# A change to a kernel

A Trainium2 kernel in raw Bass. Each change is traced through the code before it is run; then its result is given, and at the end why.

## The inputs

From the reference program:

~~~python
D_MODEL = 1024
BATCH = 1
SEQ = 256
DEPTH = 1
HQ_A = 8
HKV_A = 2
DH_A = 64
WINDOW = 128
BLOCK_A = 128
H_B = 4
DK_B = 128
DV_B = 256
GK_RANK = 16
GATE_NORMALIZER = 16.0
CHUNK_B = 64
SUB_B = 16
D_FF = 2816
CONV_W = 3
EPS = 1e-6
QA_W = HQ_A * DH_A
KVA_W = HKV_A * DH_A
QKB_W = H_B * DK_B
VB_W = H_B * DV_B
SPLITS = (QA_W, KVA_W, KVA_W, QKB_W, QKB_W, VB_W, VB_W, GK_RANK, D_MODEL, D_MODEL)
IN_W = QA_W + 2 * KVA_W + 2 * QKB_W + 2 * VB_W + GK_RANK + 2 * D_MODEL
DEPTH_2 = 2
N_EVEN = (DEPTH_2 + 1) // 2
N_ODD = DEPTH_2 // 2
POOL_WINDOWS = (2, 4, 8, 16)
POOL_GROUPS = len(POOL_WINDOWS)
POOL_GROUP_DIM = D_MODEL // POOL_GROUPS
SSM_EXPAND = 2
SSM_D_INNER = SSM_EXPAND * D_MODEL
SSM_HEAD_DIM = 64
SSM_N_HEADS = SSM_D_INNER // SSM_HEAD_DIM
SSM_N_GROUPS = 8
SSM_HEADS_PER_GROUP = SSM_N_HEADS // SSM_N_GROUPS
SSM_D_STATE = 128
SSM_CONV = 4
SSM_CHUNK = 128
SSM_BC_DIM = SSM_N_GROUPS * SSM_D_STATE
SSM_CONV_DIM = SSM_D_INNER + 2 * SSM_BC_DIM
N_EXPERTS = 8
def setup_inputs(seed=0):
    out = dict(first_inputs(seed))
    for name, value in second_inputs(seed + 1).items():
        if name != "x":
            out[name + "_2"] = value
    return out
def setup_inputs(seed=0):
    import zlib
    import numpy as np
    out = dict(_drawn_inputs(seed))
    spreads = {}
    factors = {'q_norm_g': 2.897, 'k_norm_g': 3.176, 'sinks': 9.761, 'conv_b': 2.866}
    for name, (base, spread) in spreads.items():
        noise = np.random.default_rng([zlib.crc32(name.encode()), seed]).standard_normal(out[name].shape)
        drawn = base * np.exp(spread * noise) if base else spread * noise
        out[name] = jnp.asarray(drawn.astype(out[name].dtype))
    for name, factor in factors.items():
        out[name] = (out[name] * factor).astype(out[name].dtype)
    return out
~~~

## The kernel

This version passes the check below. Parts that the changes do not touch are left out, as marked.

~~~python
import concourse.bass as bass
from concourse import mybir
from contextlib import ExitStack
F32 = mybir.dt.float32
F32R = mybir.dt.float32r
BF16 = mybir.dt.bfloat16
I32 = mybir.dt.int32
ALU = mybir.AluOpType
ACT = mybir.ActivationFunctionType
AX = mybir.AxisListType
P = 128
S = 256
T = S // P
D = 1024
DC = D // P
EPS, SSM_EPS = 1e-6, 1e-5
QA, KVA, QKB, VB, GKR = 512, 128, 512, 1024, 16
DH, HKV, GQ = 64, 2, 4
HB, DKB, DVB = 4, 128, 256
# ... lines 20 to 24 left out
C_GA = C_GK + GKR
# ... lines 26 to 30 left out
DI, BC, NH, NG, HPG, HD = 2048, 1024, 32, 8, 4, 64
# ... lines 32 to 36 left out
UC = 2048
RAW, SPL = 6, 3
WB = 512
# ... lines 40 to 46 left out
UNIT = schedule()
# ... lines 48 to 64 left out
def block_kernel(nc, I, out, stop="all"):
    ctx = ExitStack()
    with ctx:
        def sb(name, shape, dt=F32):
            return ctx.enter_context(nc.sbuf_tensor(name, shape, dt))
        def sem(name):
            return ctx.enter_context(nc.semaphore(name))
# ... lines 72 to 86 left out
        raw = sb("raw", [P, RAW, UC])
        w_hi = sb("w_hi", [P, SPL, UC], F32R)
        w_lo = sb("w_lo", [P, SPL, UC], F32R)
        a0_hi = sb("a0_hi", [P, DC, S], F32R)
        a0_lo = sb("a0_lo", [P, DC, S], F32R)
        A1_AT = 212960
        a1_hi = nc.alloc_sbuf_tensor_at("a1_hi", [P, DC, S], F32R, offset=A1_AT)
        a1_lo = nc.alloc_sbuf_tensor_at("a1_lo", [P, DC, S], F32R, offset=A1_AT + 4 * DC * S)
        gla = nc.alloc_sbuf_tensor_at("gla", [P, 4, T, HB, P], F32, offset=A1_AT)
        x = sb("x_res", [P, T, D])
        arena = sb("arena", [P, 15496])
        vec = sb("vec", [P, 3 * P])
        cst = sb("cst", [P, 7 * P + 1])
        lmask = sb("lmask", [P, 7, P], BF16)
        rowv = sb("rowv", [P, 8 + 3 * NH])
        stat = sb("stat", [P, 64])
        sm = sb("sm", [P, 9, T * NH])
# ... lines 104 to 109 stand in the diff
        h_lo = nc.alloc_sbuf_tensor_at("h_lo", [P, T, D], F32R, offset=ARENA_AT + 4 * 11808)
        ident, upper, lower, ones = (cst[:, k * P:(k + 1) * P] for k in range(4))
        amask = cst[:, 4 * P:6 * P]
        iota_row, iota_col = cst[:, 6 * P:7 * P], cst[:, 7 * P:7 * P + 1]
        wgk = sm[0:GKR, 0:8, :].rearrange("p a b -> p (a b)")
        sinks, dt_bias, a_log, d_skip = rowv[:, 0:8], rowv[:, 8:40], rowv[:, 40:72], rowv[:, 72:104]
        ss, sd, rstd = stat[:, 0:2], stat[:, 2:4], stat[:, 4:6]
        def region(at, *dims):
# ... lines 118 to 130 left out
        TMP = 11808
        z = region(0, T, IN_W)
        h = region(TMP, T, D)
        junk = region(TMP + T * D, D)
        vrow = region(TMP + 3072, 3, P)
        ps = [ctx.enter_context(nc.psum_tensor(f"ps{b}", [P, 512], F32)) for b in range(8)]
        raw_full = [sem(f"raw_full{k}") for k in range(RAW)]
        hi_done, lo_done, unit_used = sem("hi_done"), sem("lo_done"), sem("unit_used")
        s_vrow, s_rowv, s_small = sem("s_vrow"), sem("s_rowv"), sem("s_small")
        s_const, s_out = sem("s_const"), sem("s_out")
        s_vecT, s_vec = sem("s_vecT"), sem("s_vec")
        s_mixrow, s_x = sem("s_mixrow"), [sem(f"s_x{t}") for t in range(T)]
# ... lines 143 to 149 stand in the diff
                self.eng, self.sem, self.n, self.base, self.per = eng, sem(name), 0, rounds, per
            def link(self, ins):
                self.n += 1
                ins.then_inc(self.sem, 1)
                self.eng.wait_ge(self.sem, self.base * self.per + self.n)
            def again(self, rounds, per):
                self.n, self.base, self.per = 0, rounds, per
            def close(self):
                assert self.n == self.per, (self.n, self.per)
        block = ctx.enter_context(nc.Block())
        PHASES = ["mix", "ffn0", "pool", "ffn1", "ssd", "all"]
        level = PHASES.index(stop)
        UPD = {"mix": 4, "ffn0": 8, "pool": 12, "ffn1": 16, "ssd": 20}
        def used(u, rounds=0):
            return RAW * rounds + u + 1
# ... lines 165 to 170 left out
        LAST = [UNIT["ffn0"], UNIT["pool"], UNIT["ffn1"], UNIT["dt"], UNIT["moe"], UNIT["moe"] + 1000][level]
        def split_hi(act, u, rounds=0):
# ... lines 173 to 175 left out
            if u >= SPL:
                act.wait_ge(unit_used, RAW * rounds + u - SPL + 1)
            for part in (slice(0, UC // 2), slice(UC // 2, UC)):
                nc.scalar.activation(w_hi[:, u % SPL, part], raw[:, u % RAW, part], ACT.Copy).then_inc(hi_done, 1)
        def split_lo(dve, u, rounds=0):
            if u >= LAST:
                return
            for n, part in enumerate((slice(0, UC // 2), slice(UC // 2, UC))):
                dve.wait_ge(hi_done, 2 * RAW * rounds + 2 * u + n + 1)
                last = nc.vector.tensor_tensor(w_lo[:, u % SPL, part], raw[:, u % RAW, part],
                                               w_hi[:, u % SPL, part].bitcast(F32), ALU.subtract)
            last.then_inc(lo_done, 1)
        def mm3(o, lh, ll, rh, rl, start, stop):
            nc.tensor.matmul(o, lh, rh, start=start, stop=False, skip_group_check=True)
            nc.tensor.matmul(o, lh, rl, start=False, stop=False, skip_group_check=True)
            return nc.tensor.matmul(o, ll, rh, start=False, stop=stop, skip_group_check=True)
        def mm_rows(pe, u, banks, rounds=0, n=WB, halves=(0, 1), turn=None, middle=None):
            for half in halves:
                pe.wait_ge(lo_done, RAW * rounds + u + half + 1)
                slot = (u + half) % SPL
                for k in range(4):
# ... lines 197 to 199 left out
                    for t in range(T):
                        cols = slice(k * n, (k + 1) * n)
                        last = mm3(banks[t][:, 0:n], a0_hi[:, kc, t * P:(t + 1) * P], a0_lo[:, kc, t * P:(t + 1) * P],
                                   w_hi[:, slot, cols], w_lo[:, slot, cols], kc == 0, kc == DC - 1)
                    if middle and k == 1:
                        middle()
                last.then_inc(unit_used, 1)
        def mm_cols(pe, u, outs, rounds=0, n=WB, turn=None, middle=None):
            for half in range(2):
# ... lines 209 to 211 left out
                slot = (u + half) % SPL
                for k in range(4):
# ... lines 214 to 216 left out
                    for f in range(n // P):
                        cols = slice(k * n + f * P, k * n + (f + 1) * P)
                        last = mm3(outs[f], w_hi[:, slot, cols], w_lo[:, slot, cols], a0_hi[:, kc, :], a0_lo[:, kc, :],
                                   kc == 0 and f % 2 == 0, kc == DC - 1)
                last.then_inc(unit_used, 1)
        def mm_down(pe, u, src_hi, src_lo, banks, first, last_one, rounds=0, tiles=T, nk=2, second_tile=None):
            pe.wait_ge(lo_done, RAW * rounds + u + 1)
            slot = u % SPL
            for k in range(nk):
                for t in range(tiles):
                    if second_tile and k == 0 and t == 1:
                        second_tile()
                    lh, ll = src_hi[:, k, t * P:(t + 1) * P], src_lo[:, k, t * P:(t + 1) * P]
                    for half in range(2):
                        cols = slice(k * D + half * 512, k * D + (half + 1) * 512)
                        mm = mm3(banks[2 * t + half][:, :], lh, ll, w_hi[:, slot, cols], w_lo[:, slot, cols],
                                 first and k == 0, last_one and k == nk - 1)
            mm.then_inc(unit_used, 1)
# ... lines 235 to 257 stand in the diff
                    act.wait_ge(x_new, 4 * n - 2 + 2 * t + (1 if name == "ffn1" and t == 0 else 0))
                chain.link(nc.scalar.activation(junk, x[:, t, :], ACT.Square, accum_out=ss[:, t:t + 1]))
                nc.scalar.activation(sd[:, t:t + 1], ss[:, t:t + 1], ACT.Sqrt, scale=1.0 / D, bias=EPS).then_inc(sq_sum, 1)
        def norm_dve(dve, name, chain):
            n = NORMS.index(name)
            for t in range(T):
                dve.wait_ge(sq_sum, T * (n + (1 if name in ("moe", "final") else 0)) + t + 1)
                chain.link(nc.vector.reciprocal(rstd[:, t:t + 1], sd[:, t:t + 1]))
                if name == "moe":
# ... lines 267 to 272 stand in the diff
        Y_BANKS = (0, 2, 1, 3)
        def turn_at(name, c):
            at = (c // 4 % 2) * S
            bank = Y_BANKS[c % 4] if name == "y" else TURN_BANK[name] + c % 4
# ... lines 277 to 288 stand in the diff
                    if q:
                        pe.wait_ge(turn_lo, 2 * TURN[name] + 8 * (q - 1) + b + 5)
                    for c in (8 * q + b, 8 * q + b + 4):
                        for t in range(T):
                            last = nc.tensor.transpose(turn_at(name, c)[:, t * P:(t + 1) * P], src[:, t, c * P:(c + 1) * P],
                                                       ident)
                    last.then_inc(turned, 1)
        def turn_act(act, name, dst_hi, chunks, bank=0):
            for b in range(chunks // 2):
                act.wait_ge(turned, TURN[name] + b + 1)
                nc.scalar.activation(dst_hi(2 * b, 2), ps[bank + b][:, :].rearrange("p (c s) -> p c s", c=2),
                                     ACT.Copy).then_inc(turn_hi, 2)
        def turn_gain_act(act, name, dst_hi, chunks, gain, first=0):
            for c in range(first, chunks):
                if c % 8 < 4:
                    act.wait_ge(turned, TURN[name] + 4 * (c // 8) + c % 4 + 1)
# ... lines 305 to 307 left out
                nc.scalar.activation(dst_hi(c, 1), turn_at(name, c), ACT.Copy, scale=vec[:, g:g + 1]).then_inc(turn_hi, 1)
        def turn_dve(dve, name, dst_hi, dst_lo, chunks, bank=0):
# ... lines 310 to 313 left out
        def turn_gain_dve(dve, name, dst_hi, dst_lo, chunks, gain, first=0):
            for c in range(first, chunks):
                dve.wait_ge(turn_hi, 2 * TURN[name] + c + 1)
                g = gain(c)
                nc.vector.scalar_tensor_tensor(dst_lo(c, 1), turn_at(name, c), vec[:, g:g + 1], dst_hi(c, 1).bitcast(F32),
# ... lines 319 to 356 left out
        p_band, p_inv, p_tmp, p_scale = region(3072, 4, 3 * P), region(4608, 4, P), region(5120, 4 * WB), region(8192, D)
# ... lines 358 to 391 left out
        at_ss, at_sd, at_n, at_T, at_c = (sem("at_" + k) for k in ("ss", "sd", "n", "T", "c"))
        at_sc, at_m, at_e, at_pt, at_pc, at_o, at_y = (sem("at_" + k) for k in ("sc", "m", "e", "pt", "pc", "o", "y"))
        gl_T, gl_c, gl_g, gl_y, gl_l, gl_b = (sem("gl_" + k) for k in ("T", "c", "g", "y", "l", "b"))
        gl_d, gl_e, gl_p, gl_a, gl_m = (sem("gl_" + k) for k in ("d", "e", "p", "a", "m"))
        gl_i, gl_x, gl_k, gl_kT, gl_kc, gl_s, gl_sc, gl_o, gl_ss, gl_sd, gl_r, gl_on, gl_yb = (
            sem("gl_" + k) for k in ("i", "x", "k", "kT", "kc", "s", "sc", "o", "ss", "sd", "r", "on", "yb"))
        br_g, br_a, br_m = sem("br_g"), sem("br_a"), sem("br_m")
        f_one, f_tap, f_conv, f_silu, f_mult, f_hi, f_lo, f_vec = (
            sem("f_" + k) for k in ("one", "tap", "conv", "silu", "mult", "hi", "lo", "vec"))
        pl_band, pl_ready = sem("pl_band"), sem("pl_ready")
        pl_scaled, pl_half = sem("pl_scaled"), sem("pl_half")
        fin_done = sem("fin_done")
        sd_raw, sd_T, st_gate, sy_rstd = sem("sd_raw"), sem("sd_T"), sem("st_gate"), sem("sy_rstd")
        sd_y, sd_l, sd_dta, sd_acs, sd_te, sd_ex = (sem("sd_" + k) for k in ("y", "l", "dta", "acs", "te", "ex"))
        c_vec, c_tap, c_one, c_two, c_conv, c_silu = (sem("c_" + k) for k in ("vec", "tap", "one", "two", "conv", "silu"))
        xt_ps, xt_act, xt_dve, zs_done = sem("xt_ps"), sem("xt_act"), sem("xt_dve"), sem("zs_done")
        st_skip, st_xd, st_seg, st_ex, st_cb, st_w, st_y, st_s, st_sc, st_acc = (
            sem("st_" + k) for k in ("skip", "xd", "seg", "ex", "cb", "w", "y", "s", "sc", "acc"))
        sy_gated, sy_done = sem("sy_gated"), sem("sy_done")
        r_T, r_h, r_hd, r_w, r_sel, r_first, r_lg, r_m, r_e, r_g, r_rank, r_tab, r_diag, r_bc = (
            sem("r_" + k) for k in ("T", "h", "hd", "w", "sel", "first", "lg", "m", "e", "g", "rank", "tab", "diag", "bc"))
        m_pk, m_gather, m_ahi, m_alo, m_silu, m_mult, m_tr, m_phi, m_plo, m_y_done, m_scat = (
            sem("m_" + k) for k in ("p", "gather", "ahi", "alo", "silu", "mult", "tr", "phi", "plo", "y", "scat"))
        m_yhi, m_gates, m_half = sem("m_yhi"), sem("m_gates"), sem("m_half")
        up_tail = sem("up_tail")
        m_rows, m_rowc, m_hhi, m_hlo = sem("m_rows"), sem("m_rowc"), sem("m_hhi"), sem("m_hlo")
        pool_in, s_moe_g = sem("pool_in"), sem("s_moe_g")
        @block.gpsimd
        def _(pool):
            n = [0]
            def link(ins):
                n[0] += 1
                ins.then_inc(s_const, 1)
                pool.wait_ge(s_const, n[0])
# ... lines 426 to 462 left out
            if level >= PHASES.index("pool"):
                pool.wait_ge(x_new, UPD["mix"])
# ... lines 465 to 479 left out
                pool.dma_start(p_scale, I["pool_scale_2"].to_broadcast([P, D])).then_inc(pool_in, 16)
# ... lines 481 to 500 left out
            if level >= PHASES.index("all"):
                pool.wait_ge(sq_sum, 12)
                pool.dma_start(moe_g, I["moe_norm_w_2"].to_broadcast([P, D])).then_inc(s_moe_g, 16)
                pool.wait_ge(x_new, UPD["ssd"])
                pool.dma_start(fin_w, I["final_norm_w_2"].unsqueeze(0).to_broadcast([P, D])).then_inc(pool_in, 16)
# ... lines 506 to 516 left out
                with pool.Fori(0, n_tasks) as i:
                    L.again(i, 3)
                    pool.wait_ge(x_new, 4 * i + UPD["ssd"])
# ... lines 520 to 538 left out
        def _(sp):
# ... lines 540 to 653 left out
            if level < 5:
                sp.wait_ge(x_new, 4 * (level + 1))
# ... lines 656 to 662 left out
        def _(act):
# ... lines 664 to 677 left out
            def at_copy_turned():
                act.wait_ge(at_T, 1)
                for c in range(5):
                    g = V_QG if c < 4 else V_KG
                    last = nc.scalar.activation(at_qkT[:, c, :], ps[4 + c // 2][:, (c % 2) * S:(c % 2 + 1) * S], ACT.Copy,
                                                scale=vec[:, g:g + 1])
                last.then_inc(at_c, 1)
            def at_exp(step):
# ... lines 686 to 688 left out
                for c in range(4):
                    s = at_s[step][:, c * w:(c + 1) * w]
                    last = nc.scalar.activation(s, s, ACT.Exp, bias=at_neg[step][:, c:c + 1],
                                                accum_out=at_sum[step][:, c:c + 1])
# ... lines 693 to 710 left out
            def gl_log():
# ... lines 712 to 714 left out
                nc.scalar.activation(g_qe, g_qe, ACT.Ln, bias=1.0).then_inc(gl_l, 1)
            def gl_exp(n):
                act.wait_ge(gl_d, n + 1)
                nc.scalar.activation(g_f[n % 4], g_f[n % 4], ACT.Exp, scale=1.0 / GATE_NORM).then_inc(gl_e, 1)
            def gl_exp_ends():
                act.wait_ge(gl_i, 1)
                nc.scalar.activation(g_kd, g_kd, ACT.Exp, scale=1.0 / GATE_NORM)
                nc.scalar.activation(g_qs, g_b[:, 1], ACT.Exp, scale=1.0 / GATE_NORM).then_inc(gl_x, 1)
# ... lines 723 to 731 left out
            def gl_squares(t):
# ... lines 733 to 738 left out
                nc.scalar.activation(stat[:, 28 + 4 * t:32 + 4 * t], stat[:, 8 + 4 * t:12 + 4 * t], ACT.Sqrt,
                                     scale=1.0 / DVB, bias=EPS).then_inc(gl_sd, 1)
            for w in range(24):
# ... lines 742 to 746 left out
                if w == 4:
                    act.wait_ge(s_vec, 2)
                    act.wait_ge(at_ss, 1)
                    nc.scalar.activation(stat[:, 28:48], stat[:, 8:28], ACT.Sqrt, scale=1.0 / DH, bias=EPS).then_inc(at_sd, 1)
# ... lines 751 to 788 left out
                if w % 2:
                    i = w // 2
                    cols = block_cols(i)
                    act.wait_ge(unit_used, used(u0 + w))
# ... lines 793 to 800 left out
            nc.scalar.activation(z[:, :, C_GA:C_GA + D], z[:, :, C_GA:C_GA + D], ACT.Sigmoid).then_inc(br_g, 1)
            for u in range(4, 6):
                split_hi(act, u0 + u)
            nc.scalar.activation(z[:, :, C_GB:C_GB + D], z[:, :, C_GB:C_GB + D], ACT.Sigmoid).then_inc(br_g, 1)
# ... lines 805 to 808 left out
            def ffn(f):
# ... lines 810 to 812 left out
                def first_tap(i, nf=4):
                    for fc in range(nf):
                        last = nc.scalar.activation(f_acc[:, fc, :], ps[fc // 2][:, (fc % 2) * S:(fc % 2 + 1) * S],
                                                    ACT.Identity, scale=taps[:, 2, fc:fc + 1],
                                                    bias=taps[:, 4, fc:fc + 1])
                        if fc % 2 == 1:
                            last.then_inc(f_tap, 1)
                def step(us, rounds, gate_unit, i, nf=4, dst=0, hi=True):
                    split_hi(act, us[0], rounds)
                    split_hi(act, us[1], rounds)
                    act.wait_ge(unit_used, used(gate_unit, rounds))
# ... lines 824 to 856 left out
            if level >= 4:
                D0, X0, Z0, O0 = UNIT["dt"], UNIT["xbc"], UNIT["z"], UNIT["sout"]
# ... lines 859 to 867 left out
                nc.scalar.activation(lg2, lg2, ACT.Ln, bias=1.0).then_inc(sd_l, 1)
                def conv_block(b, rounds, blk, chunk):
                    split_hi(act, X0 + 2 * b + 3, rounds)
                    act.wait_ge(unit_used, used(X0 + 2 * b + 1, rounds))
                    act.wait_ge(c_vec, blk + 1)
                    for fc in range(4):
                        last = nc.scalar.activation(c_acc[:, fc, :], ps[2 * (b % 3) + fc // 2][:, (fc % 2) * S:(fc % 2 + 1) * S],
                                                    ACT.Identity, scale=taps[:, 3, fc:fc + 1],
                                                    bias=taps[:, 4, fc:fc + 1])
# ... lines 877 to 893 left out
                def z_out(b):
                    act.wait_ge(unit_used, used(Z0 + 2 * b + 1))
# ... lines 896 to 898 left out
                def decays(k):
# ... lines 900 to 903 left out
                    for r in range(HPG):
                        hd = t * NH + HPG * g + r
                        last = nc.scalar.activation(s_ex[k % 3][:, r, :], ps[k % 2][:, r * P:(r + 1) * P], ACT.Relu,
                                                    scale=-1.0, bias=acs[:, hd:hd + 1])
                    C.link(last)
                    nc.scalar.activation(s_ex[k % 3], s_ex[k % 3], ACT.Exp, scale=-1.0).then_inc(st_ex, 1)
# ... lines 910 to 915 left out
                split_hi(act, O0 + 1)
                z_out(3)
                for k in range(2 * NG):
# ... lines 919 to 924 left out
                    if k == 4:
                        split_hi(act, O0 + 2)
                turn_gain_act(act, "y", chunks_two(a0_hi, a1_hi), DC, lambda c: V_GN + c)
                split_hi(act, O0 + 3)
                split_hi(act, O0 + 4)
                turn_gain_act(act, "y", chunks_two(a0_hi, a1_hi), 2 * DC, lambda c: V_GN + c, DC)
                split_hi(act, O0 + 5)
                sqrt_table(act)
                for t in range(T):
                    C.link(nc.scalar.activation(ssd_junk, xs[:, t, :], ACT.Square, accum_out=ss[:, t:t + 1]))
                nc.scalar.activation(sd, ss, ACT.Sqrt, scale=1.0 / DI, bias=SSM_EPS).then_inc(sq_sum, T)
                for u in range(6, 10):
                    split_hi(act, O0 + u)
            if level >= 5:
# ... lines 939 to 947 stand in the diff
                act.wait_ge(r_m, 1)
                nc.scalar.activation(m_rt[:, 20, 0:T], m_rt[:, 20, 0:T], ACT.Exp).then_inc(r_e, 1)
                split_hi(act, M0 + 2)
                def slots_by_row():
                    act.wait_ge(r_bc, 1)
                    for k in range(2):
                        last = nc.scalar.activation(m_bc[:, 2 * k:2 * k + 2, :],
                                                    ps[k][:, :].rearrange("p (a s) -> p a s", a=2), ACT.Copy)
# ... lines 956 to 971 left out
                def gate_up_hi(n, rows=None):
                    split_hi(act, M0, n)
                    split_hi(act, M0 + 1, n)
                    act.wait_ge(unit_used, RAW * n + M0)
# ... lines 976 to 980 left out
                def task_hi(i, more):
# ... lines 982 to 997 left out
                    for k in range(2):
                        if k == 0:
                            act.wait_ge(m_half, i + 1)
                        else:
                            act.wait_ge(unit_used, RAW * n + (M0 + 6))
                        nc.scalar.activation(y_hi[:, 4 * k:4 * k + 4, :], ps[4 + k][:, :].rearrange("p (c s) -> p c s", c=4),
                                             ACT.Copy, scale=m_gate).then_inc(m_yhi, 1)
                def first_silu(n, first=False):
# ... lines 1006 to 1008 left out
                    act.wait_ge(unit_used, used(M0 + 1, n))
# ... lines 1010 to 1023 left out
                for t in range(T):
                    act.wait_ge(x_new, 4 * n_last + (UPD["ssd"] + 3 + t))
                    C.link(nc.scalar.activation(junk, x[:, t, :], ACT.Square, accum_out=ss[:, t:t + 1]))
                    nc.scalar.activation(sd[:, t:t + 1], ss[:, t:t + 1], ACT.Sqrt, scale=1.0 / D, bias=EPS).then_inc(sq_sum, 1)
        @block.vector
        def _(dve):
# ... lines 1030 to 1096 left out
            def gl_diag(t):
                dve.wait_ge(gl_a, t + 1)
                nc.vector.tensor_tensor(g_acc[:, t], ps[7][:, :].rearrange("p (h i) -> p h i", h=HB),
                                        bcast(ident, 1, HB), ALU.mult).then_inc(gl_m, 1)
# ... lines 1101 to 1123 left out
            for w in range(24):
# ... lines 1125 to 1168 left out
                if w % 2:
                    i = w // 2
                    cols = block_cols(i)
                    dve.wait_ge(unit_used, used(u0 + w))
                    nc.vector.tensor_copy(z[:, 1, cols], ps[2 * (i % 2) + 1][:, 0:cols.stop - cols.start]).then_inc(z_dve, 1)
                if w == 23:
                    gl_norm(1)
            turn_gain_dve(dve, "yb", chunks_of(a0_hi), chunks_of(a0_lo), DC, lambda c: V_G2 + c % 2)
# ... lines 1177 to 1180 left out
            dve.wait_ge(unit_used, used(u0 + 1))
            for t in range(T):
                for half in range(2):
                    cols = slice(C_GA + half * 512, C_GA + (half + 1) * 512)
                    last = nc.vector.tensor_tensor(merged[:, t, half * 512:(half + 1) * 512], ps[2 * t + half][:, :],
                                                   z[:, t, cols], ALU.mult)
# ... lines 1187 to 1191 left out
            for t in range(T):
                if t == 0:
                    dve.wait_ge(tile_done, 1)
                else:
                    dve.wait_ge(unit_used, used(UNIT["wb"] + 3))
                for half in range(2):
                    at = slice(half * 512, (half + 1) * 512)
                    gb = z[:, t, C_GB + half * 512:C_GB + (half + 1) * 512]
                    C.link(nc.vector.tensor_tensor(gb, ps[4 + 2 * t + half][:, :], gb, ALU.mult))
                    nc.vector.tensor_tensor(merged[:, t, at], merged[:, t, at], gb, ALU.add).then_inc(br_m, 1)
# ... lines 1202 to 1218 stand in the diff
                for g in range(4):
                    last = nc.vector.tensor_scalar(p_inv[:, g, :], iota_row, 1.0, float(2 << g), ALU.add, ALU.min)
                C.link(last)
                C.link(nc.vector.reciprocal(p_inv, p_inv))
                C.link(nc.vector.tensor_tensor(p_band[:, :, 0:P], p_band[:, :, 0:P], p_inv, ALU.mult))
                nc.vector.tensor_tensor(p_band[:, :, 0:P], p_band[:, :, 0:P], bcast(ident, 1, 4),
                                        ALU.subtract).then_inc(pl_ready, 1)
            def ffn(f):
                u0 = UNIT[f"ffn{f}"]
                norm_dve(dve, f"ffn{f}", C)
                turn_gain_dve(dve, f"ffn{f}", chunks_of(a0_hi), chunks_of(a0_lo), DC,
                         lambda c: (V_FFN if f == 0 else V_DENSE) + c)
                def step(us, rounds, up_unit, i, nf=4, dst=0):
# ... lines 1232 to 1257 left out
                    dve.wait_ge(unit_used, used(up_unit, rounds))
# ... lines 1259 to 1269 left out
                    step([u0 + 6 + k for k in range(6)], i, u0 + 9, i + 1)
                step([u0 + 30, u0 + 31], 0, u0 + 29, 5, 2, 4)
                for u in range(32, 35):
                    if u0 + u == UNIT["pool"]:
                        weights = raw[:, UNIT["pool"] % RAW, :].rearrange("p (g k n) -> p g k n", g=4, k=2)
                        dve.wait_ge(pool_in, 16)
                        dve.wait_ge(raw_full[UNIT["pool"] % RAW], 16 * (UNIT["pool"] // RAW + 1))
                        nc.vector.tensor_tensor(weights, weights,
# ... lines 1278 to 1284 stand in the diff
                norm_dve(dve, "pool", C)
                turn_gain_dve(dve, "pooled", chunks_of(a1_hi), chunks_of(a1_lo), DC, lambda c: V_POOL + c)
                split_lo(dve, UNIT["ffn1"] + 1)
                for half in range(2):
                    for t in range(T):
                        if half == 0:
                            dve.wait_ge(pl_half, t + 1)
                        elif t == 0:
                            dve.wait_ge(tile_done, 4)
                        else:
                            dve.wait_ge(unit_used, used(UNIT["pool"]))
                        at = slice(half * 512, (half + 1) * 512)
                        nc.vector.tensor_tensor(x[:, t, at], x[:, t, at], ps[4 + 2 * t + half][:, :],
                                                ALU.add).then_inc(x_new, 1)
            if level >= 3:
                ffn(1)
            if level >= 4:
                D0, X0, Z0, O0 = UNIT["dt"], UNIT["xbc"], UNIT["z"], UNIT["sout"]
                norm_dve(dve, "ssd", C)
                turn_gain_dve(dve, "ssd", chunks_of(a0_hi), chunks_of(a0_lo), DC, lambda c: V_SSD + c)
                dve.wait_ge(unit_used, used(D0))
# ... lines 1306 to 1321 left out
                def conv_block(b, rounds, blk):
                    split_lo(dve, X0 + 2 * b + 3, rounds)
                    dve.wait_ge(c_vec, blk + 1)
                    for tap, done in ((2, c_one), (1, c_two), (0, c_conv)):
# ... lines 1326 to 1334 left out
                        last.then_inc(done, 1)
                        if tap:
                            dve.wait_ge(done, blk + 1)
# ... lines 1338 to 1384 left out
                split_lo(dve, O0 + 1)
                dve.wait_ge(zs_done, 4)
                for k in range(2 * NG):
# ... lines 1388 to 1390 left out
                    if k == 4:
                        split_lo(dve, O0 + 2)
                turn_gain_dve(dve, "y", chunks_two(a0_hi, a1_hi), chunks_two(a0_lo, a1_lo), DC, lambda c: V_GN + c)
                split_lo(dve, O0 + 3)
                split_lo(dve, O0 + 4)
                turn_gain_dve(dve, "y", chunks_two(a0_hi, a1_hi), chunks_two(a0_lo, a1_lo), 2 * DC, lambda c: V_GN + c, DC)
                for u in range(5, 10):
                    split_lo(dve, O0 + u)
                nc.vector.tensor_tensor(wr[:, :, :], wr[:, :, :], bcast(vec[:, V_MOE:V_MOE + DC], 2, NE), ALU.mult).then_inc(r_w, 1)
                dve.wait_ge(sq_sum, 12)
# ... lines 1401 to 1411 stand in the diff
            if level >= 5:
                M0 = UNIT["moe"]
                def norm_tile(t):
                    dve.wait_ge(sq_sum, T * (NORMS.index("moe") + 1) + t + 1)
                    dve.wait_ge(s_moe_g, 16)
                    C.link(nc.vector.reciprocal(rstd[:, t:t + 1], sd[:, t:t + 1]))
                    nc.vector.scalar_tensor_tensor(h[:, t, :], x[:, t, :], rstd[:, t:t + 1], moe_g, ALU.mult,
                                                   ALU.mult).then_inc(h_ready, 1)
# ... lines 1420 to 1437 left out
                dve.wait_ge(sq_sum, T * (NORMS.index("moe") + 1) + T)
                C.link(nc.vector.reciprocal(rstd[:, 1:2], sd[:, 1:2]))
                dve.wait_ge(r_lg, 1)
                for t in range(T):
                    last = nc.vector.tensor_scalar(lg[:, t], ps[4][:, t * NE:(t + 1) * NE], rstd[:, t:t + 1], None, ALU.mult)
# ... lines 1443 to 1454 left out
                nc.vector.scalar_tensor_tensor(h[:, 1, :], x[:, 1, :], rstd[:, 1:2], moe_g, ALU.mult,
                                               ALU.mult).then_inc(h_ready, 1)
# ... lines 1457 to 1511 left out
                def product(n, up_used):
                    dve.wait_ge(m_silu, n + 1)
                    dve.wait_ge(unit_used, up_used)
# ... lines 1515 to 1549 left out
                def scatter_add(i):
                    for half in range(2):
                        for t in range(T):
                            dve.wait_ge(m_scat, 4 * i + 2 * half + t + 1)
                            at = slice(half * 512, (half + 1) * 512)
                            nc.vector.tensor_tensor(x[:, t, at], x[:, t, at], ps[SCAT[2 * t + half]][:, :],
                                                    ALU.add).then_inc(x_new, 1)
# ... lines 1557 to 1574 left out
                for t in range(T):
                    dve.wait_ge(sq_sum, T * (NORMS.index("final") + 1) + t + 1)
# ... lines 1577 to 1580 left out
        def _(pe):
            pe.wait_ge(s_const, 4)
            pe.wait_ge(s_mixrow, 16)
            nc.tensor.transpose(ps[7][:, 0:8], vrow[0:8, 0, :], ident[0:8, 0:8]).then_inc(s_vecT, 1)
            def turn_vectors():
# ... lines 1586 to 1590 left out
                nc.tensor.transpose(ps[7][:, 2 * P:3 * P], vrow[:, 2, :], ident).then_inc(s_vecT, 1)
# ... lines 1592 to 1679 left out
            def ya_turn():
                pe.wait_ge(at_y, 2)
                for b in range(2):
# ... lines 1683 to 1686 left out
                    last.then_inc(turned, 1)
# ... lines 1688 to 1768 left out
            for w in range(24):
                i = w // 2
                cols = block_cols(i)
# ... lines 1772 to 1793 left out
            for t in range(T):
                for half in range(2):
                    pe.wait_ge(br_m, 2 * t + half + 1)
                    for b in (2 * half, 2 * half + 1):
# ... lines 1798 to 1800 left out
                        if t == T - 1:
                            last.then_inc(turned, 1)
# ... lines 1803 to 1811 left out
            def ffn(f):
                u0 = UNIT[f"ffn{f}"]
                turn_norm_pe(pe, f"ffn{f}", turned)
# ... lines 1815 to 1837 left out
                pe.wait_ge(f_lo, 6 * f + 6)
                mm_down_last(pe, u0 + 32, a1_hi[:, 4:6], a1_lo[:, 4:6], ps[4:8])
            if level >= 1:
                ffn(0)
            if level >= 2:
                pe.wait_ge(pl_ready, 1)
                pe.wait_ge(h_ready, T * NORMS.index("pool") + 1)
                for b in range(4):
# ... lines 1846 to 1857 stand in the diff
                                   (2, 1, None), (3, 1, unit_used)):
                    pe.wait_ge(turn_lo, 2 * TURN["pooled"] + 2 * g + 2)
                    for k in range(2):
                        c = 2 * g + k
                        cols = slice(c * 256, (c + 1) * 256)
                        last = mm3(ps[4 + 2 * t + g // 2][:, (g % 2) * 256:(g % 2 + 1) * 256],
                                   a1_hi[:, c, t * P:(t + 1) * P], a1_lo[:, c, t * P:(t + 1) * P],
                                   w_hi[:, u % SPL, cols], w_lo[:, u % SPL, cols], k == 0, k == 1)
                    if done is not None:
                        last.then_inc(done, 1)
            if level >= 3:
                ffn(1)
            if level >= 4:
                D0, X0, Z0, O0 = UNIT["dt"], UNIT["xbc"], UNIT["z"], UNIT["sout"]
                turn_norm_pe(pe, "ssd", turned)
                pe.wait_ge(lo_done, D0 + 1)
                for kc in range(DC):
                    pe.wait_ge(turn_lo, 2 * TURN["ssd"] + kc + 1)
                    cols = slice(kc * NH, (kc + 1) * NH)
                    last = mm3(ps[6][0:NH, 0:S], w_hi[:, D0 % SPL, cols], w_lo[:, D0 % SPL, cols], a0_hi[:, kc, :],
                               a0_lo[:, kc, :], kc == 0, kc == DC - 1)
                last.then_inc(unit_used, 1)
                def turn_dt():
                    pe.wait_ge(sd_raw, 1)
                    for t in range(T):
                        last = nc.tensor.transpose(ps[6][:, S + t * NH:S + (t + 1) * NH], dt_raw[0:NH, t * P:(t + 1) * P],
                                                   ident[0:NH, 0:NH])
# ... lines 1885 to 1950 left out
                for k in range(2 * NG):
# ... lines 1952 to 1959 left out
                    if k == 2 * NG - 2:
                        pe.wait_ge(st_gate, 8)
                        turn_gain_pe(pe, "y", xs, 2 * DC, (0,), (0, 1))
                turn_gain_pe(pe, "y", xs, 2 * DC, (0,), (2, 3))
                pe.wait_ge(st_acc, 2 * NG)
                for k in range(8):
                    if k == 2:
                        pe.wait_ge(st_gate, 2 * NG)
                        turn_gain_pe(pe, "y", xs, 2 * DC, (1,))
                    pe.wait_ge(turn_lo, 2 * (TURN["y"] + k + 1))
                    hi, lo = (a0_hi, a0_lo) if k < 4 else (a1_hi, a1_lo)
                    at = slice(2 * (k % 4), 2 * (k % 4) + 2)
                    if k < 7:
                        mm_down(pe, O0 + k, hi[:, at], lo[:, at], ps[4:8], k == 0, False)
                    else:
                        mm_down_last(pe, O0 + k, hi[:, at], lo[:, at], ps[4:8])
# ... lines 1976 to 1983 stand in the diff
                        last.then_inc(r_T, 1)
                pe.wait_ge(r_w, 1)
                for t in range(T):
                    for c in range(DC):
                        if c % 4 == 0:
                            pe.wait_ge(r_h if c // 4 == t else r_hd, t + 1)
                        last = nc.tensor.matmul(ps[4][:, t * NE:(t + 1) * NE], m_xT[:, c, t * P:(t + 1) * P], wr[:, c, :],
                                                start=(c == 0), stop=(c == DC - 1), skip_group_check=True)
# ... lines 1992 to 1994 left out
                nc.tensor.matmul(ps[5][:, 0:2 * NE], upper, sel[:, 0:2 * NE], start=True, stop=True, skip_group_check=True)
                nc.tensor.matmul(ps[5][:, NE:2 * NE], ones, sel[:, 0:NE], start=False, stop=True,
                                 skip_group_check=True).then_inc(r_first, 1)
# ... lines 1998 to 2007 left out
                def gather(i):
                    pe.wait_ge(m_pk, i + 1)
                    for c in range(DC):
# ... lines 2011 to 2016 left out
                def gather_rows(i):
                    pe.wait_ge(m_pk, i + 2)
                    pe.wait_ge(m_hlo, T)
                    for half in range(2):
                        for t in range(T):
                            cols = slice(512 * half, 512 * (half + 1))
# ... lines 2023 to 2033 left out
                def project(u, bank, rounds, tokens=None):
                    for half in range(2):
# ... lines 2036 to 2038 left out
                        slot = (M0 + u + half) % SPL
                        for k in range(4):
                            kc = 4 * half + k
                            cols = slice(k * WB, (k + 1) * WB)
                            last = mm3(bank[:, :], a0_hi[:, kc, 0:P], a0_lo[:, kc, 0:P], w_hi[:, slot, cols],
                                       w_lo[:, slot, cols], kc == 0, kc == DC - 1)
                        last.then_inc(unit_used, 1)
# ... lines 2046 to 2050 left out
                def down_by_half(u, src_hi, src_lo, rounds):
                    pe.wait_ge(lo_done, RAW * rounds + u + 1)
                    slot = u % SPL
                    for half in range(2):
                        for k in range(2):
                            cols = slice(k * D + half * 512, k * D + (half + 1) * 512)
                            mm = mm3(ps[4 + half][:, :], src_hi[:, k, 0:P], src_lo[:, k, 0:P], w_hi[:, slot, cols],
                                     w_lo[:, slot, cols], False, k == 1)
                        mm.then_inc(unit_used if half else m_half, 1)
# ... lines 2060 to 2074 left out
                def task(i, more):
                    pe.wait_ge(x_new, 4 * i + UPD["ssd"])
# ... lines 2077 to 2093 left out
                def scatter(i):
                    pe.wait_ge(m_pk, i + 2)
                    for half in range(2):
                        pe.wait_ge(m_y_done, 2 * i + half + 1)
                        for t in range(T):
                            cols = slice(4 * half, 4 * half + 4)
# ... lines 2100 to 2104 left out
                pe.wait_ge(h_ready, T * NORMS.index("moe") + T)
# ... lines 2106 to 2141 left out
~~~

## The check

Each version is built for the chip and then run in the instruction-level simulator with its race detector on. The run must end, and the outputs must be finite and agree with the reference within bounds. A version can fail by a data race, a semaphore race, a deadlock, NaN or inf, wrong values, a read of memory that it has not written, or a refusal by the build. The simulator fills memory that was never written with NaN and refuses most reads of bytes that still belong to an earlier tile.

## Change 1, to the kernel above

~~~diff
--- before.py
+++ after.py
@@ -104,6 +104,7 @@
         taps = sb("taps", [P, SCONV + 1, 4])
         wr = sb("wr", [P, DC, NE])
         tasks = sb("tasks", [1, 16], I32)
+        ss_half = sb("ss_half", [P, 1])[:, 0:1]
         ARENA_AT = 139392
         h_hi = nc.alloc_sbuf_tensor_at("h_hi", [P, T, D], F32R, offset=ARENA_AT)
         m_pr = nc.alloc_sbuf_tensor_at("m_pr", [P, T, P], F32R, offset=ARENA_AT + 4 * T * D)
@@ -143,7 +144,7 @@
         x_new, sq_sum, h_ready = sem("x_new"), sem("sq_sum"), sem("h_ready")
         turned, turn_hi, turn_lo = sem("turned"), sem("turn_hi"), sem("turn_lo")
         z_act, z_dve = sem("z_act"), sem("z_dve")
-        tile_done = sem("tile_done")
+        tile_done, half_done, h_half = sem("tile_done"), sem("half_done"), sem("h_half")
         N_CONST = 10 + 4 * 7
         class Chain:
             def __init__(self, eng, name, rounds=0, per=0):
@@ -235,23 +236,34 @@
         def mm_down_last(pe, u, src_hi, src_lo, banks, nk=2):
             pe.wait_ge(lo_done, u + 1)
             slot = u % SPL
-            for t in range(T):
-                for k in range(nk):
-                    lh, ll = src_hi[:, k, t * P:(t + 1) * P], src_lo[:, k, t * P:(t + 1) * P]
-                    for half in range(2):
-                        cols = slice(k * D + half * 512, k * D + (half + 1) * 512)
-                        mm = mm3(banks[2 * t + half][:, :], lh, ll, w_hi[:, slot, cols], w_lo[:, slot, cols],
-                                 False, k == nk - 1)
-                mm.then_inc(unit_used if t else tile_done, 1)
+            for t, parts, done in ((0, [(k, half) for k in range(nk) for half in range(2)], tile_done),
+                                   (1, [(k, 0) for k in range(nk)], half_done),
+                                   (1, [(k, 1) for k in range(nk)], unit_used)):
+                for k, half in parts:
+                    cols = slice(k * D + half * 512, k * D + (half + 1) * 512)
+                    mm = mm3(banks[2 * t + half][:, :], src_hi[:, k, t * P:(t + 1) * P], src_lo[:, k, t * P:(t + 1) * P],
+                             w_hi[:, slot, cols], w_lo[:, slot, cols], False, k == nk - 1)
+                mm.then_inc(done, 1)
         def sqrt_table(act):
             nc.scalar.activation(stat[:, 6:7], ident[:, 0:1], ACT.Sqrt)
         NORMS = ["mix", "ffn0", "pool", "ffn1", "ssd", "moe", "final"]
+        HALVES = ["ffn0", "pool", "ffn1", "ssd"]
+        def square_halves(act, chain, updates):
+            act.wait_ge(x_new, updates - 1)
+            chain.link(nc.scalar.activation(junk[:, 0:512], x[:, 1, 0:512], ACT.Square, accum_out=ss[:, 1:2]))
+            chain.link(nc.scalar.activation(ss_half, ss[:, 1:2], ACT.Identity, scale=1.0 / D, bias=EPS))
+            act.wait_ge(x_new, updates)
+            chain.link(nc.scalar.activation(junk[:, 0:512], x[:, 1, 512:D], ACT.Square, accum_out=ss[:, 1:2]))
+            nc.scalar.activation(sd[:, 1:2], ss[:, 1:2], ACT.Sqrt, scale=1.0 / D, bias=ss_half).then_inc(sq_sum, 1)
         def norm_act(act, name, chain):
             n = NORMS.index(name)
             if name == "mix":
                 act.wait_ge(s_const, 4)
             sqrt_table(act)
             for t in range(T):
+                if name != "mix" and t == 1:
+                    square_halves(act, chain, 4 * n)
+                    continue
                 if name == "mix":
                     act.wait_ge(s_x[t], 16)
                 if name not in ("mix", "final"):
@@ -267,6 +279,9 @@
                     dve.wait_ge(s_moe_g, 16)
                     nc.vector.scalar_tensor_tensor(h[:, t, :], x[:, t, :], rstd[:, t:t + 1], moe_g, ALU.mult,
                                                    ALU.mult).then_inc(h_ready, 1)
+                elif name in ("ffn0", "pool", "ffn1", "ssd") and t == 1:
+                    nc.vector.tensor_scalar(h[:, 1, 0:512], x[:, 1, 0:512], rstd[:, 1:2], None, ALU.mult).then_inc(h_half, 1)
+                    nc.vector.tensor_scalar(h[:, 1, 512:D], x[:, 1, 512:D], rstd[:, 1:2], None, ALU.mult).then_inc(h_ready, 1)
                 elif name != "final":
                     nc.vector.tensor_scalar(h[:, t, :], x[:, t, :], rstd[:, t:t + 1], None, ALU.mult).then_inc(h_ready, 1)
         TURN_BANK = {"mix": 2, "ffn0": 2, "ffn1": 2, "ssd": 2, "pooled": 0, "yb": 4, "moe": 0}
@@ -277,12 +292,22 @@
             return ps[bank][:, at:at + S]
         def turn_norm_pe(pe, name, done):
             for t in range(T):
-                pe.wait_ge(h_ready, T * NORMS.index(name) + t + 1)
-                for b in range(4):
-                    for c in (b, b + 4):
+                if t == 0 or name == "mix":
+                    pe.wait_ge(h_ready, T * NORMS.index(name) + t + 1)
+                    for b in range(4):
+                        for c in (b, b + 4):
+                            last = nc.tensor.transpose(turn_at(name, c)[:, t * P:(t + 1) * P], h[:, t, c * P:(c + 1) * P], ident)
+                        if t == T - 1:
+                            last.then_inc(done, 1)
+                else:
+                    for c in range(DC):
+                        if c == 0:
+                            pe.wait_ge(h_half, HALVES.index(name) + 1)
+                        if c == 4:
+                            pe.wait_ge(h_ready, T * NORMS.index(name) + t + 1)
                         last = nc.tensor.transpose(turn_at(name, c)[:, t * P:(t + 1) * P], h[:, t, c * P:(c + 1) * P], ident)
-                    if t == T - 1:
-                        last.then_inc(done, 1)
+                        if c >= 4:
+                            last.then_inc(done, 1)
         def turn_gain_pe(pe, name, src, chunks, parts=None, banks=range(4)):
             for q in parts or range(chunks // 8):
                 for b in banks:
@@ -939,9 +964,12 @@
                 M0 = UNIT["moe"]
                 sqrt_table(act)
                 for t in range(T):
-                    act.wait_ge(x_new, UPD["ssd"] - 2 + 2 * t)
-                    C.link(nc.scalar.activation(junk, x[:, t, :], ACT.Square, accum_out=ss[:, t:t + 1]))
-                    nc.scalar.activation(sd[:, t:t + 1], ss[:, t:t + 1], ACT.Sqrt, scale=1.0 / D, bias=EPS).then_inc(sq_sum, 1)
+                    if t == 0:
+                        act.wait_ge(x_new, UPD["ssd"] - 2)
+                        C.link(nc.scalar.activation(junk, x[:, 0, :], ACT.Square, accum_out=ss[:, 0:1]))
+                        nc.scalar.activation(sd[:, 0:1], ss[:, 0:1], ACT.Sqrt, scale=1.0 / D, bias=EPS).then_inc(sq_sum, 1)
+                    else:
+                        square_halves(act, C, UPD["ssd"])
                     act.wait_ge(r_T, 3 * t + 1)
                     nc.scalar.activation(m_xT[:, 4 * t:4 * t + 4, t * P:(t + 1) * P], ps[3 * t][:, :].rearrange("p (c s) -> p c s", c=4),
                                          ACT.Copy).then_inc(r_h, 1)
@@ -1202,17 +1230,17 @@
             turn_dve(dve, "merged", chunks_of(a1_hi), chunks_of(a1_lo), DC)
             for u in range(8, 12):
                 split_lo(dve, u0 + u)
-            def update(u_last, n):
+            def update(u_last, n, nth):
                 for t in range(T):
-                    if t == 0:
-                        dve.wait_ge(tile_done, n)
-                    else:
-                        dve.wait_ge(unit_used, used(u_last))
                     for half in range(2):
+                        if t == 0 and half == 0:
+                            dve.wait_ge(tile_done, n)
+                        if t == 1:
+                            dve.wait_ge(unit_used if half else half_done, used(u_last) if half else nth)
                         at = slice(half * 512, (half + 1) * 512)
                         nc.vector.tensor_tensor(x[:, t, at], x[:, t, at], ps[4 + 2 * t + half][:, :],
                                                 ALU.add).then_inc(x_new, 1)
-            update(UNIT["wo"] + 3, 2)
+            update(UNIT["wo"] + 3, 2, 2)
             def pool_tables():
                 dve.wait_ge(s_const, N_CONST)
                 dve.wait_ge(pl_band, 4)
@@ -1278,7 +1306,7 @@
                                                 bcast(p_scale.rearrange("p (g n) -> p g n", g=4), 2, 2),
                                                 ALU.mult).then_inc(pl_scaled, 1)
                     split_lo(dve, u0 + u)
-                update(u0 + 32, 3 + 2 * f)
+                update(u0 + 32, 3 + 2 * f, 3 + f)
             if level >= 1:
                 ffn(0)
             if level >= 2:
@@ -1401,11 +1429,11 @@
                 nc.vector.reciprocal(rstd, sd).then_inc(sy_rstd, 1)
                 dve.wait_ge(sy_rstd, 1)
                 for t in range(T):
-                    if t == 0:
-                        dve.wait_ge(tile_done, 6)
-                    else:
-                        dve.wait_ge(unit_used, used(O0 + 7))
                     for half in range(2):
+                        if t == 0 and half == 0:
+                            dve.wait_ge(tile_done, 6)
+                        if t == 1:
+                            dve.wait_ge(unit_used if half else half_done, used(O0 + 7) if half else 5)
                         at = slice(half * 512, (half + 1) * 512)
                         nc.vector.scalar_tensor_tensor(x[:, t, at], ps[4 + 2 * t + half][:, :], rstd[:, t:t + 1], x[:, t, at],
                                                        ALU.mult, ALU.add).then_inc(x_new, 1)
@@ -1846,12 +1874,15 @@
                     for c in (b, b + 4):
                         nc.tensor.matmul(turn_at("pooled", c), h[:, 0, c * P:(c + 1) * P], p_band[:, c // 2, 0:S],
                                          start=(c < 4), stop=False, skip_group_check=True)
-                pe.wait_ge(h_ready, T * NORMS.index("pool") + 2)
-                for b in range(4):
-                    for c in (b, b + 4):
-                        last = nc.tensor.matmul(turn_at("pooled", c)[:, P:S], h[:, 1, c * P:(c + 1) * P], p_band[:, c // 2, S:3 * P],
-                                                start=False, stop=True, skip_group_check=True)
-                    last.then_inc(turned, 1)
+                for c in range(DC):
+                    if c == 0:
+                        pe.wait_ge(h_half, HALVES.index("pool") + 1)
+                    if c == 4:
+                        pe.wait_ge(h_ready, T * NORMS.index("pool") + 2)
+                    last = nc.tensor.matmul(turn_at("pooled", c)[:, P:S], h[:, 1, c * P:(c + 1) * P], p_band[:, c // 2, S:3 * P],
+                                            start=False, stop=True, skip_group_check=True)
+                    if c >= 4:
+                        last.then_inc(turned, 1)
                 u = UNIT["pool"]
                 pe.wait_ge(lo_done, u + 1)
                 for g, t, done in ((0, 0, None), (0, 1, None), (1, 0, pl_half), (1, 1, pl_half), (2, 0, None), (3, 0, tile_done),
@@ -1976,8 +2007,11 @@
             if level >= 5:
                 M0 = UNIT["moe"]
                 for t in range(T):
-                    pe.wait_ge(x_new, UPD["ssd"] - 2 + 2 * t)
                     for b in range(2):
+                        if t == 0 and b == 0:
+                            pe.wait_ge(x_new, UPD["ssd"] - 2)
+                        if t == 1:
+                            pe.wait_ge(x_new, UPD["ssd"] - 1 + b)
                         for c in range(4):
                             last = nc.tensor.transpose(ps[2 * t + b][:, c * P:(c + 1) * P],
                                                        x[:, t, (4 * b + c) * P:(4 * b + c + 1) * P], ident)
~~~

### Trace

1. Hunks in order:
- `ss_half`, a new [P,1] fp32 tensor after `tasks`.
- Semaphores `half_done`, `h_half`.
- `mm_down_last` split into tile 0 (banks 4,5), tile 1 half 0 (bank 6), tile 1 half 1 (bank 7).
- `HALVES`, `square_halves`, and `norm_act` calling it for t=1.
- `norm_dve` writes `h[:,1]` in two halves.
- `turn_norm_pe` takes t=1 in chunk order.
- The moe squares on ACT use `square_halves`.
- `update` gains `nth`; mix passes 2, ffn passes 3+f.
- The sout update waits `half_done` 5.
- The pooled matmuls for t=1 go in chunk order.
- The moe transposes wait x_new 18, 19, 20.

2. Space. Does `ss_half` move the hard-coded arena or reach `A1_AT` = 212960? `arena` is allocated before it, so `ARENA_AT` = 139392 stays. From there, rounding each tensor up to 32 B: arena 61984 gives 201376; vec 1536, 202912; cst 3588 to 3616, 206528; lmask 1792, 208320; rowv 416, 208736; stat 256, 208992; sm 2304, 211296; taps 80 to 96, 211392; wr 256, 211648; tasks 64, 211712. `ss_half` ends by 211744, which is 1216 B below `a1_hi`. No overlay is touched.

3. `mm_down_last`. Tile 0 runs (k,half) = (0,0),(0,1),(1,0),(1,1), as before. Tile 1 runs k=0,1 into bank 6 and increments `half_done`, then k=0,1 into bank 7 and increments `unit_used`. Each bank still gets both k terms with start False, so the sums are complete. The Trainium skill says matmuls complete in program order, so `unit_used` on the last one covers every read of the weight slot. DVE reads bank 6 while PE writes bank 7: different banks, hence no collision.

4. Is the `half_done` count right? Each call adds one. The `tile_done` waits are 1 (wb), 2 (wo), 3 (ffn0), 4 (pool, its own `then_inc`), 5 (ffn1), 6 (sout). Without pool, the calls number wb 1, wo 2, ffn0 3, ffn1 4, sout 5. The waits are 2, 3+0, 3+1, 5. The wb and wo calls on PE are left out; wb's `tile_done` 1 on banks `4 + 2 * t + half` fits this helper, and no other printed code raises it there. The counts agree on what is printed.

5. `update`. Trips: (0,0) waits tile_done; (0,1) nothing, since bank 5 was finished by the same increment; (1,0) `half_done >= nth`, bank 6; (1,1) `unit_used >= used(u_last)`, bank 7. The x_new increments keep their order: t0h0, t0h1, t1h0, t1h1.

6. Are the `square_halves` thresholds right for every norm? ffn0: updates=4, the first Square waits 3, which is t1h0. pool: 7 and 8. ssd: 15 and 16. moe: 19 and 20, after the sout loop in the same t-then-half order. ffn1 differs: the pool update loops half outside, giving (h0,t0)=9, (h0,t1)=10, (h1,t0)=11, (h1,t1)=12. The wait for 11 covers increment 10, so `x[:,1,0:512]` is final; 12 covers the rest. The t=0 wait for ffn1 remains 12-2+0+1=11. Correct.

7. Arithmetic and hazards inside `square_halves`. Square sums half 0 into `ss[:,1:2]`; Identity gives `ss_half` = s0/D + EPS; the second Square overwrites `ss[:,1:2]` with s1; Sqrt yields sqrt(s1/D + ss_half). That is the full root mean square with EPS counted once. Could Identity read a stale accumulator, or the second Square overwrite too early? Both the first Square and Identity are `chain.link`ed, so ACT waits for completion; the second Square is linked ahead of Sqrt. `junk[:,0:512]` is written twice with links between, and t=0's Square on junk is linked too. The bias is a [P,1] fp32 SBUF operand, the pointer form the ScalarE page allows.

8. Across norms: is the old Sqrt's read of `ss_half` ordered before the next Identity write? Sqrt increments sq_sum; DVE waits for it in `norm_dve`, and only later emits x_new updates for the next stage; ACT waits on x_new. The chain closes. The same chain covers `ss[:,1:2]` and `sd[:,1:2]`. In ssd, the wide Sqrt over `ss` adds T to sq_sum, and DVE waits for 12 before the sout updates that lead to 18. sq_sum still rises once per tile, so DVE's waits for 13 and 14 hold.

9. `norm_dve`. The reciprocal is linked, then two writes of `h[:,1]` follow, raising `h_half` and `h_ready`. The DVE page warns that a following op may read a fresh result stale without a semaphore; here the link supplies it. `h_half` reaches 1,2,3,4 for ffn0, pool, ffn1, ssd, matching `HALVES.index(name) + 1`. `h_ready` keeps two per norm; mix uses the whole-row branch. PE reads columns 0..511 while DVE writes 512..1023: disjoint bytes.

10. `turn_norm_pe`. For t=1, c=0 waits `h_half` and transposes chunk 0; c=3 ends at column 512; c=4 waits `h_ready`. Increments occur at c=4,5,6,7. Bank index is base + c%4, so c=4 completes bank base+0, which also received c=0. The consumer waits `turned >= TURN + c%4 + 1`: bank 0 at +1, bank 3 at +4. PE never returns to a bank after announcing it. Does PE enter banks 4,5 while DVE still updates x? The t=0 transposes wait `h_ready`, raised after all four updates in DVE order. Mix still raises `turned` four times at t=1.

11. Pooled matmuls. The t=0 pass starts each of banks 0..3 once at c<4; the t=1 pass has start False throughout and writes columns `P:S` of each half bank. Order c=0..7 changes no operand. Increments come at c=4..7, after both users of each bank. `h_half >= 2` covers c<4 and `h_ready >= 6` covers c>=4.

12. Moe transposes. t=0: b=0 waits 18. t=1: b=0 waits 19 and reads chunks 0..3 of `x[:,1]`, into bank 2; b=1 waits 20, chunks 4..7, bank 3. Do old readers of bank 2 still run? The y turns were consumed before, because PE's down matmuls waited `turn_lo` for every pair. ACT waits `r_T` 1 and 4, for banks 0 and 3, unchanged. ACT reaching `square_halves` waits on `r_T` 1, which PE raises after x_new 18, and on DVE increments that need PE's earlier projection, so no cycle forms.

13. Semaphores: two additions; the printed names come to roughly 150 plus chains, under the 256 on the core, of which some are reserved. Each new semaphore has one incrementing engine and monotone waits.

14. Weighing. The riskiest new access is ACT's half-row Square before the last x update, with pool's half-outer order; the wait for `updates - 1` = 11, above the needed 10, closes it. The reused accumulator is closed by the links. The remaining doubt is the unprinted wb/wo calls that set the `half_done` count. The forecast is a pass.

Verdict before the run: it passes the check (chance of passing: 90 in 100).

### Result

The version passed the check. It also gave the right result on a Trainium2 chip.

## Why change 1 passed

A near version failed with a data race:

~~~text
PsumBankConflict: PSUM bank conflict (core 0): DVE READ(ps6) and the earlier PE WRITE(ps6) both use PSUM bank 6, partitions 0-31, and nothing orders them: the earlier instruction is PE instruction #1050 and engine DVE is only synchronized with PE instructions through #1044.
Prior Instruction I-5775 :  PE Matmult out=[dt.float32@ps6_set:[[512, 128], [1, 512]]] in=[dt.float32r@w_hi_set+1024:[[6144, 128], [1, 512]], dt.float32r@a1_lo_50_set+1920:[[2048, 128], [1, 128]]] start_tensor_calc=False stop_tensor_calc=True tile_size=(128, 128) tile_position=(0, 0)  update:S[half_done]++1
[cut]
~~~

From that version to this one:

~~~diff
--- before.py
+++ after.py
@@ -1241,5 +1241,5 @@
                         nc.vector.tensor_tensor(x[:, t, at], x[:, t, at], ps[4 + 2 * t + half][:, :],
                                                 ALU.add).then_inc(x_new, 1)
-            update(UNIT["wo"] + 3, 2, 1)
+            update(UNIT["wo"] + 3, 2, 2)
             def pool_tables():
                 dve.wait_ge(s_const, N_CONST)
@@ -1307,5 +1307,5 @@
                                                 ALU.mult).then_inc(pl_scaled, 1)
                     split_lo(dve, u0 + u)
-                update(u0 + 32, 3 + 2 * f, 2 + f)
+                update(u0 + 32, 3 + 2 * f, 3 + f)
             if level >= 1:
                 ffn(0)
@@ -1434,5 +1434,5 @@
                             dve.wait_ge(tile_done, 6)
                         if t == 1:
-                            dve.wait_ge(unit_used if half else half_done, used(O0 + 7) if half else 4)
+                            dve.wait_ge(unit_used if half else half_done, used(O0 + 7) if half else 5)
                         at = slice(half * 512, (half + 1) * 512)
                         nc.vector.scalar_tensor_tensor(x[:, t, at], ps[4 + 2 * t + half][:, :], rstd[:, t:t + 1], x[:, t, at],
~~~

The easiest place to break was the running count on `half_done`. `mm_down_last` raises it once per call, and the wb call comes before wo. The wb product adds 1 that no printed wait consumes, so wo makes it 2. The waits `nth` = 2, then `3 + f`, then 5 for sout match calls 2 to 5. Pool raises `tile_done` but not `half_done`, so the two counts part there.

The near version waited for 1, `2 + f` and 4. The message names PE instruction #1050, a write to ps6 carrying `S[half_done]++1`. Its operand offset 1920 is 7*256 + 128, chunk 7 of `a1_lo`, tile 1; the ffn calls use only chunks 4 and 5. The sout call also ends on chunk 7 of `a1_lo`, but it comes after both ffn blocks, far later than #1050, so this is likely the wo product. The wait for 1 had already been met by wb, and DVE was synchronized only through #1044, six matmuls earlier: the two `mm3` of tile 1, half 0. That fits DVE holding only the wait on `tile_done`, 2.

The rule is the message's and the PSUM page's: two engines on one bank and quadrant must be ordered. The page adds that on trn2 a collision is an error and can return wrong data. The near version was not run on a chip.

The trace in hindsight. Step 4 decided it: it numbered the calls wb 1, wo 2, ffn0 3, ffn1 4, sout 5 and matched them to the waits 2, 3, 4, 5. Step 4 rested on left-out PE lines for the wb and wo calls, inferred from the `tile_done` waits. The near version's failure settles that doubt: a wait one lower is already met before the wo product finishes bank 6. Step 2 took the width of `taps` from a constant not printed under that name; the pass shows no overlay conflict in this run.

To carry over. When a shared helper gains a new counting semaphore, number every call that raises it, including calls whose consumer waits on something else, and compare each wait's threshold with that number.
